# A change to a kernel

A Trainium2 kernel in raw Bass. Each change is traced through the code before it is run; then its result is given, and at the end why.

## The inputs

From the reference program:

~~~python
D_MODEL = 2048
BATCH = 1
SEQ = 256
DEPTH = 1
HEAD_DIM = 128
ATTN_Q_HEADS = 8
ATTN_KV_HEADS = 2
ATTN_GROUP = ATTN_Q_HEADS // ATTN_KV_HEADS
WINDOW = 128
ATTN_BLOCK = 128
ROPE_THETA = 10000.0
RET_HEADS = 8
RET_QK_DIM = 128
RET_V_DIM = 256
RET_CHUNK = 128
PEER_HEADS = 8
PEER_N_KEYS = 128
PEER_N_EXPERTS = PEER_N_KEYS * PEER_N_KEYS
PEER_TOPK = 16
PEER_KEY_DIM = 256
PEER_HALF_DIM = PEER_KEY_DIM // 2
PEER_TOKEN_BLOCK = 128
NORM_EPS = 1e-6
ATTN_Q_W = ATTN_Q_HEADS * HEAD_DIM
ATTN_KV_W = ATTN_KV_HEADS * HEAD_DIM
RET_QK_W = RET_HEADS * RET_QK_DIM
RET_V_W = RET_HEADS * RET_V_DIM
IN_WIDTHS = (ATTN_Q_W, ATTN_KV_W, ATTN_KV_W, RET_QK_W, RET_QK_W, RET_V_W, RET_V_W, D_MODEL, D_MODEL)
IN_WIDTH = ATTN_Q_W + 2 * ATTN_KV_W + 2 * RET_QK_W + 2 * RET_V_W + 2 * D_MODEL
D_MIX = D_MODEL
ATT_HEADS = (D_MIX // 2) // HEAD_DIM
D_ATT = ATT_HEADS * HEAD_DIM
D_RNN = D_MIX - D_ATT
RNN_BLOCKS = 8
RNN_BLOCK = D_RNN // RNN_BLOCKS
CONV_WIDTH = 4
LRU_C = 8.0
def setup_inputs(seed=0):
    out = dict(first_inputs(seed))
    for name, value in second_inputs(seed + 1).items():
        if name != "x":
            out[name + "_2"] = value
    return out
def setup_inputs(seed=0):
    import zlib
    import numpy as np
    out = dict(_drawn_inputs(seed))
    spreads = {}
    factors = {'attn_sinks': 3.276,
     'mix_norm_2': 3.021,
     'b_forget_2': 3.424,
     'q_norm_2': 8.0,
     'k_norm_2': 4.865,
     'b_rec_gate_2': 21.521,
     'b_in_gate_2': 8.0,
     'ple_norm_2': 64.0,
     'ffn_norm_2': 6.499}
    for name, (base, spread) in spreads.items():
        noise = np.random.default_rng([zlib.crc32(name.encode()), seed]).standard_normal(out[name].shape)
        drawn = base * np.exp(spread * noise) if base else spread * noise
        out[name] = __import__('jax').numpy.asarray(drawn.astype(out[name].dtype))
    for name, factor in factors.items():
        out[name] = (out[name] * factor).astype(out[name].dtype)
    return out
~~~

## The kernel

This version passes the check below. Parts that the changes do not touch are left out, as marked.

~~~python
import concourse.bass as bass
from concourse import mybir
from contextlib import ExitStack
P = 128
D = 2048
T2 = 2
KC = D // P
CH = 512
SLOTS = 4
UNIT = 4096
HEADS = 8
HD = 128
# ... lines 13 to 24 left out
QA, KA, VA, QR, KR, VR, GR, P1W = 0, 1024, 1280, 1536, 2560, 3584, 5632, 7680
GATE_A, GATE_R = P1W, P1W + D
Q2, K2, V2, RN2, P2W = 0, 1024, 2048, 3072, 4096
W2_F, W2_RX, W2_RG = 3072, 3080, 4104
UA, UB, UC, UD, UE, UF, UG = 0, 30, 58, 66, 74, 94, 102
QCA, QCB, QCC, QCD, QCE, QCF, QCH = 0, 15, 23, 27, 31, 41, 45
CREDITS = 4
CONST_AT = {}
CONST_W = 0
# ... lines 34 to 42 left out
    after = {6: [("tr", QA, QA, 512)], 7: [("tr", QA + 512, QA + 512, 512)], 8: [("tr", KA, KA, 256)],
             9: [("S", 0)], 10: [("T", 0), ("V", 0), ("S", 1)], 11: [("T", 1), ("V", 1), ("S", 2)],
             12: [("T", 2), ("V", 2), ("S", 3)], 13: [("T", 3), ("V", 3)],
             15: [("tr", QR, QR, 512)], 16: [("tr", QR + 512, QR + 512, 512)],
             17: [("tr", KR, KR, 512)], 18: [("tr", KR + 512, KR + 512, 512)],
             3: [("rope", 0)], 5: [("rope", 1)], 14: [("rope", 2), ("rope", 3)],
# ... lines 49 to 67 left out
def two_blocks(nc, A, consts, out):
    f32, u32 = mybir.dt.float32, mybir.dt.uint32
    ALU, ACT, AX = mybir.AluOpType, mybir.ActivationFunctionType, mybir.AxisListType.X
    AFTER1, AFTER2 = steps_of_first_block(), steps_of_second_block()
    ds = bass.ds
    ctx = ExitStack()
    with ctx:
        def sb(name, shape, dt=f32):
            return ctx.enter_context(nc.sbuf_tensor(name, shape, dt))
        def sem(name):
            return ctx.enter_context(nc.semaphore(name))
        H = sb("H", [P, T2, D])
        XT = sb("XT", [P, T2, D])
        XS = sb("XS", [P, T2, D])
        W = sb("W", [P, SLOTS, UNIT])
        big = sb("big", [P, 19456])
        C = sb("C", [P, CONST_W])
        gains_raw = big[:, 0:256].rearrange("p (a n) -> p a n", a=2)
        GT = sb("GT", [P, 144])
        WR = sb("WR", [P, KC, 36])
# ... lines 88 to 93 stand in the diff
            return C[:, CONST_AT[name][0]:CONST_AT[name][1]]
        ident = const("ident")
        eps, iota = const("eps"), const("iota64")
# ... lines 97 to 103 left out
        P1 = big[:, 0:2 * P1W].rearrange("p (t n) -> p t n", t=2)
        KDEC = big[:, 15360:16384].rearrange("p (h d) -> p h d", h=8)
        IN = big[:, 18432:18944].rearrange("p (b t c) -> p b t c", b=2, t=2)
        KV = big[:, 18944:19456].rearrange("p (b e) -> p b e", b=2)
        QT = big[:, 0:4096].rearrange("p (t n) -> p t n", t=2)
# ... lines 109 to 111 left out
        HN = big[:, 12288:16384].rearrange("p (t n) -> p t n", t=2)
        GROW = big[:, 16384:18432]
# ... lines 114 to 120 left out
        DIAG = big[:, 18944:19456].rearrange("p (b s) -> p b s", b=4)
        PF = big[:, 18432:18944].rearrange("p (a h b) -> p a h b", a=4, h=8)
        P2 = big[:, 0:2 * P2W].rearrange("p (t n) -> p t n", t=2)
# ... lines 124 to 134 left out
        CT = small[:, 384:640]
# ... lines 136 to 139 left out
        XTE = XS[:, :, :].rearrange("p b (k s) -> p b k s", k=KC)
# ... lines 141 to 152 left out
        SELP = big[:, 8256:9280].rearrange("p (t s) -> p t s", t=2)
        iota512 = big[:, 9280:9792]
        PICK = big[:, 10304:10368].rearrange("p (t e) -> p t e", t=2)
# ... lines 156 to 168 left out
        PLACE = big[:, 10944:10948].rearrange("p (q t) -> p q t", q=2)
        WD = big[:, 11264:19456].rearrange("p (e f n) -> p e f n", e=2, f=2)
        WUP = big[:, 11264:15360].rearrange("p (k n) -> p k n", k=2)
        ss, rms, rstd = small[:, 0:2], small[:, 2:4], small[:, 4:6]
        mx, nmx, rs, es, rden = (small[:, 8 + 4 * j:12 + 4 * j] for j in range(5))
        STATS = small[:, 32:128].rearrange("p (g s) -> p g s", g=16)
        MV = small[:, 128:160].rearrange("p (g s) -> p g s", g=16)
# ... lines 176 to 187 left out
        RL = small[:, 32:112].rearrange("p (t e) -> p t e", t=2)
# ... lines 189 to 195 left out
        bank = [ctx.enter_context(nc.psum_tensor(f"bank{i}", [P, CH], f32)) for i in range(8)]
        w_loaded = [sem(f"w_loaded{s}") for s in range(SLOTS)]
        w_used = sem("w_used")
        set_free = sem("set_free")
        x_loaded, c_loaded, g_loaded = sem("x_loaded"), sem("c_loaded"), sem("g_loaded")
# ... lines 201 to 206 stand in the diff
        scored, scores_ready, exp_ready, probs_ready = (
            sem(n) for n in ("scored", "scores_ready", "exp_ready", "probs_ready"))
        probs_turned, probs_kept, attended, attn_kept = (
            sem(n) for n in ("probs_turned", "probs_kept", "attended", "attn_kept"))
# ... lines 211 to 214 left out
        keys_loaded, grow_loaded, hn_ready = sem("keys_loaded"), sem("grow_loaded"), sem("hn_ready")
        keys_turned, keys_kept, peer_scored, s_kept = (
            sem(n) for n in ("keys_turned", "keys_kept", "peer_scored", "s_kept"))
# ... lines 218 to 231 left out
        routed, route_in, route_exp, comb_ready = (
            sem(n) for n in ("routed", "route_in", "route_exp", "comb_ready"))
        ranked, rounds_ready, sel_ready, iota_loaded = (
            sem(n) for n in ("ranked", "rounds_ready", "sel_ready", "iota_loaded"))
        places_ready, packed_mm, packed_act, packed_dve, begin_ready, windows, window_ready = (
            sem(n) for n in ("places_ready", "packed_mm", "packed_act", "packed_dve", "begin_ready", "windows",
                             "window_ready"))
# ... lines 239 to 243 left out
        scat_mm, scat_added, moe_done = (sem(n) for n in ("scat_mm", "scat_added", "moe_done"))
# ... lines 245 to 247 left out
        def unit_count(u):
            return 16 * (u // SLOTS + 1)
# ... lines 250 to 255 left out
        def packed(k):
            return XPA[:, k, 0:PACKED] if k < 7 else XPB[:, k - 7, 0:PACKED]
# ... lines 258 to 270 left out
        def _(sp):
            def load(u, src, i=None, per=0, n=CH):
                if u >= SLOTS:
                    sp.wait_ge(w_used, i * per + (u - SLOTS + 1) if i is not None else u - SLOTS + 1)
                sp.dma_start(slot(u, n), src).then_inc(w_loaded[u % SLOTS], 16)
# ... lines 276 to 285 stand in the diff
                    load(UA + 4 + j, rows(w_in, 8 * (j % 2), 8, i * (2 * CH) + (2 + j // 2) * CH), i, 4)
            for u in (28, 29):
                load(u, rows(w_in, 8 * (u % 2), 8, CH * 14))
# ... lines 289 to 367 left out
            for n in range(4):
                sp.wait_ge(out_ready, n + 1)
                sp.dma_start(out_t[:, :, CH * n:CH * (n + 1)], H[:, :, CH * n:CH * (n + 1)]).then_inc(out_stored, 16)
            sp.wait_ge(out_stored, 64)
        @block.gpsimd
        def _(pool):
            r = 0
            for name in ("attn_norm", "ffn_norm", "mix_norm_2", "ffn_norm_2", "ple_norm_2"):
                pool.dma_start(gains_raw[r:r + 16, 0, :], A[name].rearrange("o (k p) -> (o k) p", p=P)).then_inc(g_loaded, 16)
                r += 16
            pool.dma_start(gains_raw[0:32, 1, :], A["conv_w_2"].rearrange("o c (k p) -> (o c k) p", p=P)).then_inc(g_loaded, 16)
            r = 32
            for name in ("conv_b_2", "b_rec_gate_2", "b_in_gate_2", "lru_lambda_2"):
                pool.dma_start(gains_raw[r:r + 8, 1, :], A[name].rearrange("o (k p) -> (o k) p", p=P)).then_inc(g_loaded, 16)
                r += 8
            pool.dma_start(rowc[:, 0:8], A["attn_sinks"].to_broadcast([P, 8])).then_inc(rows_loaded, 16)
# ... lines 384 to 393 stand in the diff
            pool.wait_ge(hn_ready, 2)
# ... lines 395 to 410 left out
            with pool.Fori(0, n_rounds) as r:
                pool.wait_ge(begin_ready, r + 1)
                pool.sem_inc(windows, 1)
                with pool.Fori(0, PAIRS // 2) as i:
                    for p in range(2):
                        pool.wait_ge(gu_used, r * (2 * PAIRS) + i * 4 + (2 * p + 2))
                        pool.sem_inc(windows, 1)
                        for e in range(2):
# ... lines 419 to 421 left out
                            last = pool.tensor_copy(XTE[:, p, 7:16, cols], XPB[:, :, ds(at, CAP)])
                        last.then_inc(window_ready, 1)
        @block.tensor
        def _(pe):
            turns = 0
# ... lines 427 to 470 stand in the diff
                for c in range(0, n, 256):
                    if turns >= 4:
                        pe.wait_ge(turn_kept, turns - 3)
                    for t in range(T2):
                        for b in range(2):
                            at = src + c + b * P
                            last = pe.transpose(bank[4 + turns % 4][:, (2 * t + b) * P:(2 * t + b + 1) * P],
# ... lines 478 to 525 left out
            def retention(i):
# ... lines 527 to 539 left out
                if i:
# ... lines 541 to 548 left out
                    pe.matmul(o[:, 0:256], IN[:, h % 2, 0, :], P1[:, 0, v:v + 256], start=True, stop=True)
# ... lines 550 to 561 stand in the diff
            for u in range(UB + 28):
# ... lines 563 to 570 stand in the diff
                        q = QCB + 2 * n + j // 2
                        if j % 2 == 0:
                            wait_set(q)
                        unit_natural(u, bank[2 * (q % 2):2 * (q % 2) + 2], xt, 8 * (j % 2), 8, j % 2 == 0, j % 2 == 1)
# ... lines 575 to 584 left out
                for step in AFTER1.get(u, ()):
# ... lines 586 to 593 left out
                        values(step[1])
# ... lines 595 to 607 stand in the diff
            last.then_inc(keys_turned, 1)
            pe.wait_ge(keys_kept, 4)
            pe.wait_ge(set_free, CREDITS + 2 * (QCD + 4))
# ... lines 611 to 630 left out
            for c, (kind, n) in enumerate(CHUNK_E):
                q = QCE + c
                ps = bank[2 * (q % 2):2 * (q % 2) + 2]
                for half in range(2):
                    u = UE + 2 * c + half
                    if half == 0:
                        wait_set(q)
# ... lines 638 to 644 stand in the diff
                            turn(P2, step[1], step[3])
# ... lines 646 to 678 left out
                                      start=False, stop=True).then_inc(cum_done, 1)
# ... lines 680 to 691 stand in the diff
                mm = pe.matmul(bank[5][:, o:o + EXPERTS], tri[:, a:a + P], PICK[:, 0, :], start=True, stop=o == 0)
            pe.matmul(bank[5][:, EXPERTS:2 * EXPERTS], tri[:, 0:P], PICK[:, 1, :], start=False, stop=True)
            for t in range(T2):
                mm = pe.matmul(bank[5][:, 2 * EXPERTS:3 * EXPERTS], tri[:, P:2 * P], PICK[:, t, :],
                               start=t == 0, stop=t == 1)
# ... lines 697 to 702 stand in the diff
                for t in range(T2):
                    mm = pe.matmul(bank[4 + k % 4][:, :], XS[:, t, k * P:(k + 1) * P], SELP[:, t, :],
                                   start=t == 0, stop=t == 1)
                mm.then_inc(packed_mm, 1)
            pe.wait_ge(packed_act, 8)
# ... lines 708 to 716 left out
            with pe.Fori(0, n_rounds) as r:
                with pe.Fori(0, PAIRS // 2) as i:
                    for p in range(2):
# ... lines 720 to 744 left out
                        for n in range(4):
                            for f in range(2):
                                for e in range(2):
                                    lo, hi = e * CAP, (e + 1) * CAP
                                    mm = pe.matmul(bank[4 + n][lo:hi, :], HIDT[:, p, f, lo:hi], WD[:, e, f, n * CH:(n + 1) * CH],
                                                   start=f == 0, stop=f == 1)
# ... lines 751 to 757 stand in the diff
            for n in range(4):
                q = QCH + n
                if n >= 2:
                    pe.wait_ge(out_ready, n - 1)
                for t in range(T2):
                    for k in range(2):
                        mm = pe.matmul(bank[4 + 2 * (n % 2) + t][:, :], PINT[:, t, k * P:(k + 1) * P],
                                       WUP[:, k, n * CH:(n + 1) * CH], start=k == 0, stop=k == 1)
                mm.then_inc(up_done, 1)
                wait_set(q)
                for j in range(2):
                    u = UG + 2 * n + j
# ... lines 770 to 775 stand in the diff
        @block.scalar
        def _(act):
            def root_mean_square(ready, value, done):
                act.wait_ge(ready, value)
                for t in range(T2):
# ... lines 781 to 791 stand in the diff
                for c in range(0, n, 256):
                    act.wait_ge(turned, turns + 1)
                    act.activation(buf[:, :, dst + c:dst + c + 256],
                                   bank[4 + turns % 4][:, :].rearrange("p (t s) -> p t s", t=2), ACT.Copy).then_inc(turn_kept, 1)
# ... lines 796 to 807 left out
            def keep_probs(n):
# ... lines 809 to 811 left out
                for kt in range(nk // P):
                    last = act.activation(pt[:, kt, :], bank[6 + kt][:, :], ACT.Copy)
                    if kt == nk // P - 1:
                        last.then_inc(probs_kept, 1)
            def keep_attended(n):
                buf, cq, _, _, _, _ = att(n)
# ... lines 818 to 834 stand in the diff
                    elif step[0] == "S":
# ... lines 836 to 853 left out
                    elif step[0] == "gate":
                        _, n, which = step
                        act.wait_ge(w_used, u + 1)
                        if n:
                            act.wait_ge(merged, n)
# ... lines 859 to 867 stand in the diff
                    for half in range(2):
                        act.activation(QT[:, :, ds(i * (2 * CH) + (c * CH + half * 256), 256)].rearrange("p t (b n) -> p b t n", b=2),
                                       bank[2 * ((QCD + c) % 2) + half][:, :].rearrange("p (b t s) -> p b t s", b=2, t=2),
                                       ACT.Copy).then_inc(set_free, 1)
            act.wait_ge(keys_turned, 1)
# ... lines 873 to 882 stand in the diff
                act.activation(gates, gates, ACT.Exp).then_inc(gate_exp, 1)
# ... lines 884 to 902 left out
            for c, (kind, n) in enumerate(CHUNK_E):
                q = QCE + c
                for half in range(2):
# ... lines 906 to 918 left out
                    for step in AFTER2.get(2 * c + half, ()):
# ... lines 920 to 936 left out
                        elif step[0] == "lru":
# ... lines 938 to 946 left out
                            act.activation(TMP, TMP, ACT.Sqrt).then_inc(gap_root, 1)
                        elif step[0] == "FC":
                            act.wait_ge(cum_done, 1)
                            act.activation(CT[0:8, :], bank[5][0:8, 0:256], ACT.Copy).then_inc(cum_kept, 1)
                        elif step[0] == "qknorm":
# ... lines 952 to 965 stand in the diff
                with act.Fori(0, PAIRS // 2) as i:
                    for p in range(2):
                        act.wait_ge(gu_used, r * (2 * PAIRS) + i * 4 + (2 * p + 6))
                        act.activation(SIL, bank[2][:, 0:DE], ACT.Silu).then_inc(silu_ready, 1)
                        act.wait_ge(selt_mm, r * PAIRS + i * 2 + (p + 1))
                        act.activation(HS[:, p, :], bank[3][:, :], ACT.Copy).then_inc(selt_kept, 1)
# ... lines 972 to 1003 stand in the diff
# ... lines 1004 to 1014 left out
            def prepare(n):
# ... lines 1016 to 1037 left out
                if n < 4:
                    TT(rden, rs, es, ALU.add)
                    dve.drain()
                    dve.reciprocal(rden, rden)
                else:
                    dve.reciprocal(rden, rs)
# ... lines 1044 to 1057 stand in the diff
                    if step[0] == "rope":
                        which = step[1]
                        at, heads, chunks = ((QA, 8, 2), (KA, 2, 3), (QR, 8, 5), (KR, 8, 7))[which]
                        dve.wait_ge(set_free, CREDITS + 2 * chunks)
                        last = rope(at, heads)
# ... lines 1063 to 1102 left out
                    elif step[0] == "merge":
# ... lines 1104 to 1108 left out
                        for t in range(T2):
                            TT(XSf[:, t * CH:(t + 1) * CH], XSf[:, t * CH:(t + 1) * CH], bank[4 + t][:, :], ALU.mult)
                            TT(XSf[:, (2 + t) * CH:(3 + t) * CH], XSf[:, (2 + t) * CH:(3 + t) * CH], bank[6 + t][:, :], ALU.mult)
                        dve.drain()
# ... lines 1113 to 1130 stand in the diff
                blocks = [(h, q) for h in range(h0, h0 + 2) for q in range(2)]
                dve.wait_ge(s_kept, g + 1)
# ... lines 1133 to 1222 left out
            dve.reciprocal(rstd, rms)
            dve.wait_ge(grow_loaded, 32)
            dve.drain()
# ... lines 1226 to 1232 stand in the diff
            for u in range(20):
                for step in AFTER2.get(u, ()):
# ... lines 1235 to 1296 left out
                    elif step[0] == "qknorm":
# ... lines 1298 to 1313 left out
                        xg = x.rearrange("p t (h d) -> p (t) h d", d=HD)
# ... lines 1315 to 1331 stand in the diff
                for t in range(T2):
                    dve.max(TOPV[:, t, g, :], seen[:, t, :])
                dve.drain()
                for t in range(T2):
# ... lines 1336 to 1412 left out
            dve.tensor_reduce(most, over, AX, ALU.add)
            dve.drain()
            TS(rounds, most, 1.0, None, ALU.add)
            dve.drain()
# ... lines 1417 to 1423 stand in the diff
                    for t in range(T2):
                        TS(SELW[:, buf, t, e * CAP:(e + 1) * CAP], iota, rank[:, t, e0 + e:e0 + e + 1],
# ... lines 1426 to 1457 left out
                dve.sem_inc(begin_ready, 1)
# ... lines 1459 to 1465 stand in the diff
                x = XSf[:, 2 * (n % 2) * CH:2 * (n % 2 + 1) * CH].rearrange("p (t n) -> p t n", t=2)
                for t in range(T2):
# ... lines 1468 to 1517 left out
    consts = nc.dram_tensor("consts", (P, CONST_W + PACKED), mybir.dt.float32, kind="ExternalInput").ap()
# ... lines 1519 to 1522 left out
~~~

## The check

Each version is built for the chip and then run in the instruction-level simulator with its race detector on. The run must end, and the outputs must be finite and agree with the reference within bounds. A version can fail by a data race, a semaphore race, a deadlock, NaN or inf, wrong values, a read of memory that it has not written, or a refusal by the build. The simulator fills memory that was never written with NaN and refuses most reads of bytes that still belong to an earlier tile.

## Change 1, to the kernel above

~~~diff
--- before.py
+++ after.py
@@ -88,6 +88,8 @@
         WF = sb("WF", [P, KC, 8])
         rowc = sb("rowc", [P, 272])
         small = sb("small", [P, 640])
+        parts = sb("parts", [P, T2, 4])
+        GP = sb("GP", [P, KC])
         idx_all = big[:, 4608:4864].bitcast(u32).rearrange("p (t n) -> p t n", t=2)
         gate_all = big[:, 4864:5120].rearrange("p (t n) -> p t n", t=2)
         def const(name):
@@ -201,6 +203,8 @@
         rows_loaded = sem("rows_loaded")
         gt_turned, gt_ready = sem("gt_turned"), sem("gt_ready")
         rms_ready, xs_ready, x_turned = sem("rms_ready"), sem("xs_ready"), sem("x_turned")
+        ident_loaded, rstd_ready, parts_ready, sum_ready = (
+            sem(n) for n in ("ident_loaded", "rstd_ready", "parts_ready", "sum_ready"))
         xt_act, xt_dve = sem("xt_act"), sem("xt_dve")
         roped = sem("roped")
         turned, turn_kept = sem("turned"), sem("turn_kept")
@@ -276,10 +280,12 @@
             def rows(w, k0, k, c, n=CH):
                 return w.rearrange("(k p) n -> p k n", p=P)[:, k0:k0 + k, ds(c, n)]
             w_in, w_ab, w_rb, w_out = A["w_in"][0], A["w_attn_branch"][0], A["w_ret_branch"][0], A["w_out"][0]
+            sp.dma_start(C[:, 0:P], consts[:, 0:P]).then_inc(ident_loaded, 16)
             sp.dma_start(H[:, :, :], A["x"][0].rearrange("(t p) n -> p t n", p=P)).then_inc(x_loaded, 16)
-            sp.dma_start(C[:, :], consts[:, 0:CONST_W]).then_inc(c_loaded, 16)
-            sp.wait_ge(g_loaded, 10 * 16)
-            for u in range(4):
+            sp.wait_ge(g_loaded, 5 * 16)
+            load(0, rows(w_in, 0, 8, 0))
+            sp.dma_start(C[:, P:], consts[:, P:CONST_W]).then_inc(c_loaded, 16)
+            for u in range(1, 4):
                 load(u, rows(w_in, 8 * (u % 2), 8, CH * (u // 2)))
             with sp.Fori(0, 6) as i:
                 for j in range(4):
@@ -384,10 +390,9 @@
             pool.dma_start(rowc[:, 8:16], A["b_forget_2"].to_broadcast([P, 8])).then_inc(rows_loaded, 16)
             pool.dma_start(rowc[:, 16:144], A["q_norm_2"].to_broadcast([P, P])).then_inc(rows_loaded, 16)
             pool.dma_start(rowc[:, 144:272], A["k_norm_2"].to_broadcast([P, P])).then_inc(rows_loaded, 16)
-            pool.dma_start(WR[:, :, 0:4], A["w_router_group_2"][0].rearrange("(p k) n -> p k n", p=P)).then_inc(rows_loaded, 16)
-            pool.dma_start(WR[:, :, 4:36], A["w_router_expert_2"][0].rearrange("(p k) n -> p k n", p=P)).then_inc(rows_loaded, 16)
-            pool.wait_ge(gt_ready, 2)
-            pool.dma_start(GT[:, 48:64], A["ffn_norm_2"].rearrange("o (p k) -> p (o k)", p=P)).then_inc(rows_loaded, 16)
+            pool.dma_start(WR[:, :, 0:4], A["w_router_group_2"][0].rearrange("(k p) n -> p k n", p=P)).then_inc(rows_loaded, 16)
+            pool.dma_start(WR[:, :, 4:36], A["w_router_expert_2"][0].rearrange("(k p) n -> p k n", p=P)).then_inc(rows_loaded, 16)
+            pool.dma_start(GP[:, :], A["ffn_norm_2"].rearrange("o (p k) -> p (o k)", p=P)).then_inc(rows_loaded, 16)
             pool.dma_start(WF[:, :, :], A["w_in_2"][0].rearrange("(k p) n -> p k n", p=P)[:, :, W2_F:W2_F + 8]).then_inc(rows_loaded, 16)
             down_t, up_t = A["peer_expert_down"][0], A["peer_expert_up"][0]
             pool.wait_ge(w_used, UE)
@@ -427,44 +432,67 @@
             def xt(k, t):
                 return XT[:, t, k * P:(k + 1) * P]
             def turn_norm(j):
-                pe.wait_ge(xs_ready, 2 * (j + 1))
+                pe.wait_ge(xs_ready, 2)
                 for k in range(KC):
                     if k >= 4:
                         pe.wait_ge(xt_dve if k % 2 else xt_act, 8 * j + (k - 4) // 2 + 1)
                     for t in range(T2):
                         last = pe.transpose(bank[4 + k % 4][:, t * P:(t + 1) * P], XS[:, t, k * P:(k + 1) * P], ident)
                     last.then_inc(x_turned, 1)
-                pe.wait_ge(xt_act, 8 * (j + 1))
-                pe.wait_ge(xt_dve, 8 * (j + 1))
-            def wait_unit(u, i=None, per=0):
-                pe.wait_ge(w_loaded[u % SLOTS], i * (16 * per // SLOTS) + unit_count(u) if i is not None else unit_count(u))
-            def wait_set(q, i=None):
-                pe.wait_ge(set_free, i * 4 + (2 * q + 2) if i is not None else 2 * q + 2)
-            def unit_natural(u, ps, lhs, k0, kn, first, last_unit, i=None, per=0):
-                wait_unit(u, i, per)
+            def turn_raw(j, ks, banks=4):
+                for k in ks:
+                    if k >= banks:
+                        pe.wait_ge(xt_dve if k % 2 else xt_act, 8 * j + (k - banks) // 2 + 1)
+                    for t in range(T2):
+                        last = pe.transpose(bank[4 + k % banks][:, t * P:(t + 1) * P], H[:, t, k * P:(k + 1) * P], ident)
+                    last.then_inc(x_turned, 1)
+            def wait_xt(j, k):
+                pe.wait_ge(xt_dve if k % 2 else xt_act, 8 * j + k // 2 + 1)
+            def wait_unit(u):
+                pe.wait_ge(w_loaded[u % SLOTS], unit_count(u))
+            def wait_set(q):
+                pe.wait_ge(set_free, 2 * q + 2)
+            def unit_natural(u, ps, lhs, k0, kn, first, last_unit, fresh=None):
+                wait_unit(u)
                 w = slot(u, CH)
                 for t in range(T2):
                     for k in range(kn):
+                        if fresh is not None and t == 0:
+                            wait_xt(fresh, k0 + k)
                         mm = pe.matmul(ps[t][:, :], lhs(k0 + k, t), w[:, k, :],
                                        start=first and k == 0, stop=last_unit and k == kn - 1)
                 mm.then_inc(w_used, 1)
-            def chunk_turned(u, ps, i=None, per=0):
-                wait_unit(u, i, per)
-                wait_unit(u + 1, i, per)
+            def chunk_turned(u, ps, fresh=None):
+                wait_unit(u)
+                wait_unit(u + 1)
                 for b in range(4):
                     o = ps[b // 2][:, (b % 2) * 256:(b % 2 + 1) * 256].rearrange("p (t s) -> p t s", t=2)
                     for k in range(KC):
+                        if fresh is not None and b == 0:
+                            wait_xt(fresh, k)
                         mm = pe.matmul(o, slot(u + k // 8, CH)[:, k % 8, b * P:(b + 1) * P],
                                        XT[:, :, k * P:(k + 1) * P], start=k == 0, stop=k == KC - 1)
                 mm.then_inc(w_used, 2)
-            def square(u0, q0, lhs):
-                with pe.Fori(0, 2) as i:
-                    for c in range(2):
-                        q, u = q0 + c, u0 + 2 * c
-                        wait_set(q, i)
-                        ps = bank[2 * (q % 2):2 * (q % 2) + 2]
-                        for j in range(2):
-                            unit_natural(u + j, ps, lhs, 8 * j, 8, j == 0, j == 1, i, 4)
+            def square(u0, q0, lhs, j, banks):
+                for c in range(4):
+                    q, u = q0 + c, u0 + 2 * c
+                    wait_set(q)
+                    ps = bank[2 * (q % 2):2 * (q % 2) + 2]
+                    unit_natural(u, ps, lhs, 0, 8, True, False)
+                    if c:
+                        pe.wait_ge(set_free, CREDITS + 2 * q)
+                        turn_raw(j, range(4 * c - 4, 4 * c), banks)
+                    unit_natural(u + 1, ps, lhs, 8, 8, False, True)
+                    if c and j == 3:
+                        route(range(4 * c - 4, 4 * c))
+                pe.wait_ge(set_free, CREDITS + 2 * (q0 + 4))
+                turn_raw(j, range(12, KC), banks)
+            def route(ks):
+                for k in ks:
+                    wait_xt(3, k)
+                    for t in range(T2):
+                        mm = pe.matmul(bank[6 + t][:, 0:36], xt(k, t), WR[:, k, :], start=k == 0, stop=k == KC - 1)
+                return mm
             def turn(buf, src, n):
                 nonlocal turns
                 pe.wait_ge(attn_kept, scored_so_far) if scored_so_far else None
@@ -550,12 +578,13 @@
                     pe.matmul(o[:, 256:512], IN[:, h % 2, 1, :], P1[:, 1, v:v + 256], start=True, stop=False)
                     pe.matmul(o[:, 256:512], P1[:, 1, QR + h * P:QR + (h + 1) * P], KV[:, h % 2, :],
                               start=False, stop=True).then_inc(ret_out, 1)
-            pe.wait_ge(c_loaded, 16)
+            pe.wait_ge(ident_loaded, 16)
+            pe.wait_ge(g_loaded, 5 * 16)
+            pe.transpose(bank[2][:, 0:80], gains_raw[0:80, 0, :], ident[0:80, 0:80]).then_inc(gt_turned, 1)
+            pe.wait_ge(x_loaded, 16)
+            turn_raw(0, range(KC))
             pe.wait_ge(g_loaded, 10 * 16)
-            pe.transpose(bank[4][:, 0:80], gains_raw[0:80, 0, :], ident[0:80, 0:80])
-            pe.transpose(bank[5][:, 0:64], gains_raw[0:64, 1, :], ident[0:64, 0:64]).then_inc(gt_turned, 1)
-            pe.wait_ge(gt_ready, 2)
-            turn_norm(0)
+            pe.transpose(bank[3][:, 0:64], gains_raw[0:64, 1, :], ident[0:64, 0:64]).then_inc(gt_turned, 1)
             ready = {QA: (roped, 1), QA + 512: (roped, 1), KA: (roped, 2), QR: (roped, 3), QR + 512: (roped, 3),
                      KR: (roped, 4), KR + 512: (roped, 4), **{GR + 512 * j: (ret_ready, 1) for j in range(4)},
                      **{VR + 512 * j: (merged, j + 1) for j in range(4)}}
@@ -563,8 +592,11 @@
                 if u < UB:
                     if u % 2 == 0:
                         wait_set(u // 2)
+                    if u == 2:
+                        pe.wait_ge(gt_ready, 2)
                     q = u // 2
-                    unit_natural(u, bank[2 * (q % 2):2 * (q % 2) + 2], xt, 8 * (u % 2), 8, u % 2 == 0, u % 2 == 1)
+                    unit_natural(u, bank[2 * (q % 2):2 * (q % 2) + 2], xt, 8 * (u % 2), 8, u % 2 == 0, u % 2 == 1,
+                                 0 if u < 2 else None)
                 else:
                     n, j = (u - UB) // 7, (u - UB) % 7
                     if j < 4:
@@ -595,13 +627,11 @@
                     elif step[0] == "R":
                         retention(step[1])
             pe.wait_ge(turn_kept, turns)
-            square(UC, QCC, lambda k, t: P1[:, t, GR + k * P:GR + (k + 1) * P])
-            turn_norm(1)
-            with pe.Fori(0, 2) as i:
-                for c in range(2):
-                    q, u = QCD + c, UD + 2 * c
-                    wait_set(q, i)
-                    chunk_turned(u, bank[2 * (q % 2):2 * (q % 2) + 2], i, 4)
+            square(UC, QCC, lambda k, t: P1[:, t, GR + k * P:GR + (k + 1) * P], 1, 4)
+            for c in range(4):
+                q, u = QCD + c, UD + 2 * c
+                wait_set(q)
+                chunk_turned(u, bank[2 * (q % 2):2 * (q % 2) + 2], 1 if c == 0 else None)
             pe.wait_ge(keys_loaded, 16)
             for b in range(16):
                 last = pe.transpose(bank[4 + b // 4][:, (b % 4) * P:(b % 4 + 1) * P], KEYS[:, b, :], ident)
@@ -638,7 +668,7 @@
                     if kind in ("q", "k", "v"):
                         unit_natural(u, ps, xt, 8 * half, 8, half == 0, half == 1)
                     elif half == 1:
-                        chunk_turned(u - 1, ps)
+                        chunk_turned(u - 1, ps, 2 if c == 0 else None)
                     for step in AFTER2.get(2 * c + half, ()):
                         if step[0] == "tr":
                             pe.wait_ge(qk_ready, ready2[step[1]])
@@ -680,12 +710,8 @@
             pe.wait_ge(attn_kept, 8)
             pe.wait_ge(rnn_ready, 1)
             square(UF, QCF, lambda k, t: P2[:, t, k * P:(k + 1) * P] if k < 8 else
-                   P2[:, t, RN2 + (k - 8) * P:RN2 + (k - 7) * P])
-            turn_norm(3)
-            for t in range(T2):
-                for k in range(KC):
-                    mm = pe.matmul(bank[4][:, 64 * t:64 * t + 36], xt(k, t), WR[:, k, :], start=k == 0, stop=k == KC - 1)
-            mm.then_inc(routed, 1)
+                   P2[:, t, RN2 + (k - 8) * P:RN2 + (k - 7) * P], 3, 2)
+            route(range(12, KC)).then_inc(routed, 1)
             pe.wait_ge(comb_ready, 1)
             tri = const("tri")
             for o, a in ((0, 0), (EXPERTS, P)):
@@ -697,6 +723,7 @@
             mm.then_inc(ranked, 1)
             pe.wait_ge(set_free, CREDITS + 2 * QCH)
             pe.wait_ge(places_ready, 1)
+            pe.wait_ge(xs_ready, 4)
             for k in range(KC):
                 if k >= 4:
                     pe.wait_ge(packed_dve if k % 2 else packed_act, (k - 4) // 2 + 1)
@@ -751,7 +778,8 @@
                             mm.then_inc(dn_used if n == 3 else y_mm, 1)
             for n in range(4):
                 scatter(n, 1, n_rounds * (2 * PAIRS) + (n // 2 + 1), n_rounds * (8 * PAIRS) + (2 * n + 7))
-            turn_norm(4)
+            pe.wait_ge(moe_done, 1)
+            turn_raw(4, range(KC))
             pe.wait_ge(ple_loaded, 32)
             turn(PIN, 0, 256)
             pe.wait_ge(turn_kept, turns)
@@ -770,6 +798,8 @@
                     wait_unit(u)
                     for t in range(T2):
                         for k in range(8):
+                            if n == 0 and t == 0:
+                                wait_xt(4, 8 * j + k)
                             mm = pe.matmul(bank[2 * (q % 2) + t][:, :], xt(8 * j + k, t), slot(u, CH)[:, k, :],
                                            start=j == 0 and k == 0, stop=j == 1 and k == 7)
                     mm.then_inc(w_used, 1)
@@ -781,11 +811,22 @@
                     act.activation(XS[:, t, :], H[:, t, :], ACT.Square, accum_out=ss[:, t:t + 1])
                 act.drain()
                 act.activation(rms, ss, ACT.Sqrt, scale=1.0 / D, bias=eps).then_inc(done, 1)
-            def keep_norm(j):
-                for k in range(0, KC, 2):
+            def keep_norm(j, k0=0, k1=KC, banks=4):
+                for k in range(k0, k1, 2):
                     act.wait_ge(x_turned, KC * j + k + 1)
-                    act.activation(XT[:, :, k * P:(k + 1) * P], bank[4 + k % 4][:, 0:256].rearrange("p (t s) -> p t s", t=2),
+                    act.activation(XT[:, :, k * P:(k + 1) * P], bank[4 + k % banks][:, 0:256].rearrange("p (t s) -> p t s", t=2),
                                    ACT.Copy, scale=GT[:, 16 * j + k:16 * j + k + 1]).then_inc(xt_act, 1)
+            def keep_square(q0, j, banks):
+                for c in range(4):
+                    keep_norm(j, 4 * c, 4 * c + 4, banks)
+                    act.wait_ge(set_free, CREDITS + 2 * (q0 + c + 1))
+                    for t in range(T2):
+                        last = act.activation(XS[:, t, c * CH:(c + 1) * CH], H[:, t, c * CH:(c + 1) * CH], ACT.Square,
+                                              accum_out=parts[:, t, c:c + 1])
+                last.then_inc(parts_ready, 1)
+                act.wait_ge(sum_ready, parts_of[j])
+                act.activation(rms, ss, ACT.Sqrt, scale=1.0 / D, bias=eps).then_inc(rms_ready, 1)
+            parts_of = {1: 1, 3: 2}
             turns = 0
             def keep_turned(buf, dst, n):
                 nonlocal turns
@@ -818,17 +859,18 @@
                 h0, t, _ = group(n)
                 act.wait_ge(attended, n + 1)
                 act.activation(buf[:, t, cq + h0 * P:cq + h0 * P + CH], bank[4][:, :], ACT.Copy).then_inc(attn_kept, 1)
+            act.wait_ge(gt_ready, 1)
+            keep_norm(0)
             act.wait_ge(c_loaded, 16)
             root_mean_square(x_loaded, 16, rms_ready)
-            act.wait_ge(gt_ready, 2)
-            keep_norm(0)
+            act.wait_ge(rstd_ready, 1)
             for u in range(UB + 28):
                 if u < UB and u % 2:
                     c = u // 2
                     act.wait_ge(w_used, u + 1)
                     for t in range(T2):
                         act.activation(P1[:, t, c * CH:(c + 1) * CH], bank[2 * (c % 2) + t][:, :],
-                                       ACT.Silu if c * CH >= GR else ACT.Copy).then_inc(set_free, 1)
+                                       ACT.Silu if c * CH >= GR else ACT.Copy, scale=rstd[:, t:t + 1]).then_inc(set_free, 1)
                 for step in AFTER1.get(u, ()):
                     if step[0] == "tr":
                         keep_turned(P1, step[2], step[3])
@@ -859,9 +901,8 @@
                         q = QCB + 2 * n + which
                         for t in range(T2):
                             act.activation(XSf[:, (2 * which + t) * CH:(2 * which + t + 1) * CH],
-                                           bank[2 * (q % 2) + t][:, :], ACT.Sigmoid).then_inc(set_free, 1)
-            root_mean_square(set_free, CREDITS + 2 * QCD, rms_ready)
-            keep_norm(1)
+                                           bank[2 * (q % 2) + t][:, :], ACT.Sigmoid, scale=rstd[:, t:t + 1]).then_inc(set_free, 1)
+            keep_square(QCC, 1, 4)
             with act.Fori(0, 2) as i:
                 for c in range(2):
                     act.wait_ge(w_used, i * 4 + (UD + 2 * c + 2))
@@ -873,10 +914,11 @@
             for b in range(4):
                 act.activation(KT[:, 4 * b:4 * b + 4, :], bank[4 + b][:, :].rearrange("p (b n) -> p b n", b=4),
                                ACT.Copy).then_inc(keys_kept, 1)
+            act.wait_ge(rstd_ready, 2)
             for r in range(8):
                 act.wait_ge(peer_scored, r + 1)
                 act.activation(S[:, r // 4, 4 * (r % 4):4 * (r % 4) + 4, :], bank[4 + r % 4][:, :].rearrange("p (b n) -> p b n", b=4),
-                               ACT.Copy).then_inc(s_kept, 1)
+                               ACT.Copy, scale=rstd[:, r // 4:r // 4 + 1]).then_inc(s_kept, 1)
             def gate_exps(g):
                 act.wait_ge(best_ready, g + 1)
                 gates = gate_all[:, g // 4, (g % 4) * BATCH:(g % 4 + 1) * BATCH]
@@ -952,14 +994,17 @@
                             act.wait_ge(hsq_ready, step[1] + 1)
                             act.activation(hrms, hrms, ACT.Sqrt, scale=1.0 / HD, bias=eps).then_inc(hrms_ready, 1)
             act.wait_ge(rows_loaded, 8 * 16)
-            root_mean_square(set_free, CREDITS + 2 * QCH, rms_ready)
-            keep_norm(3)
+            keep_square(QCF, 3, 2)
+            act.wait_ge(rstd_ready, 3)
+            for t in range(T2):
+                act.activation(XS[:, t, :].rearrange("p (k d) -> p k d", k=KC), H[:, t, :].rearrange("p (d k) -> p k d", k=KC),
+                               ACT.Copy, scale=rstd[:, t:t + 1]).then_inc(xs_ready, 1)
             act.wait_ge(route_in, 1)
             act.activation(GEXP, GEXP, ACT.Exp)
             act.activation(RSC[:, :, 0:1], RSC[:, :, 0:1], ACT.Exp).then_inc(route_exp, 1)
             for k in range(0, KC, 2):
                 act.wait_ge(packed_mm, k + 1)
-                act.activation(packed(k), bank[4 + k % 4][:, :], ACT.Copy, scale=GT[:, 48 + k:49 + k]).then_inc(packed_act, 1)
+                act.activation(packed(k), bank[4 + k % 4][:, :], ACT.Copy, scale=GP[:, k:k + 1]).then_inc(packed_act, 1)
             act.wait_ge(rounds_ready, 1)
             n_rounds = act.value_load(rounds[0:1, 0:1], min_val=1, max_val=MAX_ROUNDS)
             with act.Fori(0, n_rounds) as r:
@@ -972,32 +1017,28 @@
                         for n in (0, 2):
                             act.wait_ge(y_mm, r * (3 * PAIRS) + i * 6 + (3 * p + n + 1))
                             act.activation(YS[:, n * CH:(n + 1) * CH], bank[4 + n][:, :], ACT.Copy).then_inc(y_act, 1)
-            root_mean_square(moe_done, 1, rms_ready)
             keep_norm(4)
             keep_turned(PINT, 0, 256)
+            root_mean_square(moe_done, 1, rms_ready)
+            act.wait_ge(rstd_ready, 4)
             for n in range(4):
                 act.wait_ge(w_used, UG + 2 * n + 2)
                 if n >= 2:
                     act.wait_ge(out_ready, n - 1)
                 for t in range(T2):
                     act.activation(XSf[:, (2 * (n % 2) + t) * CH:(2 * (n % 2) + t + 1) * CH],
-                                   bank[2 * ((QCH + n) % 2) + t][:, :], ACT.Sigmoid).then_inc(set_free, 1)
+                                   bank[2 * ((QCH + n) % 2) + t][:, :], ACT.Sigmoid, scale=rstd[:, t:t + 1]).then_inc(set_free, 1)
         @block.vector
         def _(dve):
             TT, TS, STT = dve.tensor_tensor, dve.tensor_scalar, dve.scalar_tensor_tensor
-            def scale_norm(j):
+            def scale_turned(j, k0=0, k1=KC, banks=4):
+                for k in range(k0 + 1, k1, 2):
+                    dve.wait_ge(x_turned, KC * j + k + 1)
+                    TS(XT[:, :, k * P:(k + 1) * P], bank[4 + k % banks][:, 0:256].rearrange("p (t s) -> p t s", t=2),
+                       GT[:, 16 * j + k:16 * j + k + 1], None, ALU.mult).then_inc(xt_dve, 1)
+            def keep_rstd(j):
                 dve.wait_ge(rms_ready, j + 1)
-                dve.reciprocal(rstd, rms)
-                dve.drain()
-                for t in range(T2):
-                    x, o = H[:, t, :], XS[:, t, :]
-                    if j == 3:
-                        x, o = x.rearrange("p (d k) -> p k d", k=KC), o.rearrange("p (k d) -> p k d", k=KC)
-                    TS(o, x, rstd[:, t:t + 1], None, ALU.mult).then_inc(xs_ready, 1)
-                for k in range(1, KC, 2):
-                    dve.wait_ge(x_turned, KC * j + k + 1)
-                    TS(XT[:, :, k * P:(k + 1) * P], bank[4 + k % 4][:, 0:256].rearrange("p (t s) -> p t s", t=2),
-                       GT[:, 16 * j + k:16 * j + k + 1], None, ALU.mult).then_inc(xt_dve, 1)
+                dve.reciprocal(rstd, rms).then_inc(rstd_ready, 1)
             def rope(at, heads):
                 x = P1[:, :, at:at + heads * HD].rearrange("p t (h d) -> p t h d", d=HD)
                 x1, x2 = x[:, :, :, 0:64], x[:, :, :, 64:128]
@@ -1044,14 +1085,14 @@
                 dve.drain()
                 TT(sm[:, :, 0:nk], sm[:, :, 0:nk], rden.unsqueeze(2).to_broadcast([P, 4, nk]), ALU.mult).then_inc(probs_ready, 1)
             dve.sem_inc(set_free, CREDITS)
+            dve.wait_ge(gt_turned, 1)
+            dve.tensor_copy(GT[:, 0:80], bank[2][:, 0:80]).then_inc(gt_ready, 1)
+            dve.drain()
+            scale_turned(0)
+            dve.wait_ge(gt_turned, 2)
+            dve.tensor_copy(GT[:, 80:144], bank[3][:, 0:64]).then_inc(gt_ready, 1)
+            keep_rstd(0)
             dve.wait_ge(c_loaded, 16)
-            dve.wait_ge(g_loaded, 10 * 16)
-            dve.wait_ge(gt_turned, 1)
-            dve.tensor_copy(GT[:, 0:48], bank[4][:, 0:48])
-            dve.tensor_copy(GT[:, 64:80], bank[4][:, 64:80]).then_inc(gt_ready, 1)
-            dve.tensor_copy(GT[:, 80:144], bank[5][:, 0:64]).then_inc(gt_ready, 1)
-            dve.wait_ge(gt_ready, 2)
-            scale_norm(0)
             dve.wait_ge(rows_loaded, 8 * 16)
             for u in range(UB + 28):
                 for step in AFTER1.get(u, ()):
@@ -1113,18 +1154,25 @@
                         m = P1[:, :, VR + n * CH:VR + (n + 1) * CH]
                         TT(m, XSf[:, 0:1024].rearrange("p (t n) -> p t n", t=2),
                            XSf[:, 1024:2048].rearrange("p (t n) -> p t n", t=2), ALU.add).then_inc(merged, 1)
-            def add_square(u0, q0):
-                with dve.Fori(0, 2) as i:
-                    for c in range(2):
-                        dve.wait_ge(w_used, i * 4 + (u0 + 2 * c + 2))
-                        for t in range(T2):
-                            h = H[:, t, ds(i * (2 * CH) + c * CH, CH)]
-                            TT(h, bank[2 * ((q0 + c) % 2) + t][:, :], h, ALU.add).then_inc(set_free, 1)
-            add_square(UC, QCC)
-            scale_norm(1)
+            def add_square(u0, q0, j, banks):
+                for c in range(4):
+                    dve.wait_ge(w_used, u0 + 2 * c + 2)
+                    for t in range(T2):
+                        h = H[:, t, c * CH:(c + 1) * CH]
+                        TT(h, bank[2 * ((q0 + c) % 2) + t][:, :], h, ALU.add).then_inc(set_free, 1)
+                    scale_turned(j, 4 * c, 4 * c + 4, banks)
+            def add_parts():
+                parts_seen[0] += 1
+                dve.wait_ge(parts_ready, parts_seen[0])
+                dve.tensor_reduce(ss, parts[:, :, :], AX, ALU.add).then_inc(sum_ready, 1)
+            parts_seen = [0]
+            add_square(UC, QCC, 1, 4)
+            add_parts()
+            keep_rstd(1)
             dve.wait_ge(grow_loaded, 16)
+            dve.drain()
             for t in range(T2):
-                TT(HN[:, t, :], XS[:, t, :], GROW, ALU.mult).then_inc(hn_ready, 1)
+                STT(HN[:, t, :], H[:, t, :], rstd[:, t:t + 1], GROW, ALU.mult, ALU.mult).then_inc(hn_ready, 1)
             def choose(g):
                 t, h0 = g // 4, 2 * (g % 4)
                 hs = slice(h0, h0 + 2)
@@ -1226,7 +1274,12 @@
             for t in range(T2):
                 STT(H[:, t, :], H[:, t, :], rstd[:, t:t + 1], GROW, ALU.mult, ALU.mult).then_inc(x2_ready, 1)
             dve.wait_ge(x2_ready, 2)
-            scale_norm(2)
+            dve.wait_ge(rms_ready, 3)
+            dve.reciprocal(rstd, rms)
+            dve.drain()
+            for t in range(T2):
+                TS(XS[:, t, :], H[:, t, :], rstd[:, t:t + 1], None, ALU.mult).then_inc(xs_ready, 1)
+            scale_turned(2)
             dve.memset(RX[:, :, 0:4], 0.0)
             dve.memset(CT, 0.0)
             dve.drain()
@@ -1315,17 +1368,20 @@
                         TT(xg, xg, qk_gain[which].unsqueeze(1).unsqueeze(1).to_broadcast([P, 2, 8, HD]), ALU.mult).then_inc(qk_ready, 1)
                     elif step[0] == "S":
                         prepare(step[1])
-            add_square(UF, QCF)
             dve.sem_inc(hid_ready, 1)
             dve.sem_inc(scat_added, 8)
             dve.sem_inc(y_act, 2)
             dve.sem_inc(y_dve, 2)
             dve.memset(RL[:, :, 4:8], LOWEST)
-            scale_norm(3)
+            add_square(UF, QCF, 3, 2)
+            add_parts()
+            dve.wait_ge(rms_ready, 4)
+            dve.reciprocal(rstd, rms).then_inc(rstd_ready, 1)
+            dve.drain()
             dve.wait_ge(routed, 1)
-            logits = bank[4][:, 0:128].rearrange("p (t e) -> p t e", t=2)
-            dve.tensor_copy(RL[:, :, 0:4], logits[:, :, 0:4])
-            dve.tensor_copy(RL[:, :, 8:40], logits[:, :, 4:36])
+            for t in range(T2):
+                TS(RL[:, t, 0:4], bank[6 + t][:, 0:4], rstd[:, t:t + 1], None, ALU.mult)
+                TS(RL[:, t, 8:40], bank[6 + t][:, 4:36], rstd[:, t:t + 1], None, ALU.mult)
             dve.drain()
             for g in range(2):
                 seen = RL[:, :, 0:8] if g == 0 else ML
@@ -1417,7 +1473,7 @@
             dve.sem_inc(rounds_ready, 1)
             for k in range(1, KC, 2):
                 dve.wait_ge(packed_mm, k + 1)
-                TS(packed(k), bank[4 + k % 4][:, :], GT[:, 48 + k:49 + k], None, ALU.mult).then_inc(packed_dve, 1)
+                TS(packed(k), bank[4 + k % 4][:, :], GP[:, k:k + 1], None, ALU.mult).then_inc(packed_dve, 1)
             n_rounds = dve.value_load(rounds[0:1, 0:1], min_val=1, max_val=MAX_ROUNDS)
             def select(buf, rank, weight, e0):
                 for e in range(2):
@@ -1459,7 +1515,8 @@
             add_rows(n_rounds * (8 * PAIRS))
             dve.drain()
             dve.sem_inc(moe_done, 1)
-            scale_norm(4)
+            scale_turned(4)
+            keep_rstd(4)
             for n in range(4):
                 dve.wait_ge(set_free, CREDITS + 2 * (QCH + n + 1))
                 dve.wait_ge(up_done, n + 1)
~~~

### Trace

1. The diff, in order.
- New SBUF tiles `parts` [128,2,4] and `GP` [128,16], 24 fp32 a partition (96 bytes).
- New semaphores `ident_loaded`, `rstd_ready`, `parts_ready`, `sum_ready`.
- SP: the first 128 columns of `C` load first. The `g_loaded` wait goes from 160 to 80, then unit 0, the rest of `C`, and units 1 to 3.
- Pool: the router layout becomes `(k p)`. The permuted `ffn_norm_2` goes to `GP`, without the `gt_ready` wait.
- PE: raw transposes of `H`, per-block `wait_xt`, an unrolled `square`, `route` in banks 6 and 7.
- PE prologue: a `g_loaded` wait for 80, the first gains transpose in bank 2, x transposes, then a wait for 160 and the second gains transpose in bank 3.
- PE later: `chunk_turned(..., 2 if c == 0 else None)`, `xs_ready` 4 before packing, `moe_done` before norm 4.
- ACT: `scale=rstd` on copies, `keep_square` with `parts`, ordered copy of `H` to `XS`, reordered norms 0 and 4.
- DVE: `scale_turned`, `keep_rstd`, `add_parts`, scaled `HN`, scaled logits, `GP` for packing.

2. Norm algebra: is 1/rms applied exactly once? `XT` now holds H times gain. First-block copies and gates carry `scale=rstd`. `QT` is raw and `S` receives `scale=rstd[:, r // 4:r // 4 + 1]`, one scale per token tile. `HN` is H times rstd times `GROW`. Norm 2 keeps a normalised `XS`. The logits multiply by rstd. The last gate carries the scale. Each path has it once.

3. Router layout: formerly `XS` was permuted as `(d k) -> k d` and the weights were `(p k)`. Raw `XT` block k now holds features k*128+p, the weights are `(k p)`, and `GT[:, 48:64]` no longer takes the permuted `ffn_norm_2`. These agree. Packing still uses permuted `XS`, written by ACT, with permuted `GP`. `rows_loaded` still has eight DMAs: 4 rows, 2 router, `GP`, `WF`, matching 128.

4. `rms_ready` must reach 1 to 5 for norms 0 to 4. `keep_square` supplies 2 and 4, `root_mean_square` supplies 1 and 5, and the unchanged second-block site supplies 3. `rstd_ready` gets 1 from `keep_rstd(0)`, 2 from `keep_rstd(1)`, 3 after `rms_ready` 4, and 4 from `keep_rstd(4)`. ACT waits for 1, 2, 3, 4. `xs_ready` is 2 from DVE at norm 2 and 4 after ACT. Counts close.

5. Could the unrolled square deadlock? For UC=58, QCC=23: c=0 runs units 58 and 59. DVE waits `w_used` 60, adds H, and raises `set_free` to 4+48=52. At c=1 PE runs unit 60, waits CREDITS+2*24=52, and turns k=0..3. DVE takes k=1,3 and ACT k=0,2, and unit 61 follows. At c=3 the wait is 56, covering chunk 25, and turns are 8..11. After the loop the wait is CREDITS+2*27=58, covering chunk 26. No cycle appears.

6. Bank reuse with `banks=2`: k=2 uses bank 4 and waits `xt_act` 8*3+1=25, the copy of k=0. k=15 uses bank 5 and waits `xt_dve` 24+6+1=31, the copy of k=13. `route` uses only banks 6 and 7, one accumulation group in each, start at k=0 and stop at k=15. Its last waits are 32 on each side. Different banks, so no collision among these.

7. Does norm 2 lose its waits on `XT`? The trailing waits left `turn_norm`, and only the turned chunk at c=0 has `fresh=2`. `CHUNK_E` is in omitted lines, so which kind is first cannot be established. The added argument fits a turned first chunk, after which all sixteen blocks have been awaited.

8. `GT[:, 80:144]` has no direct ACT wait for `gt_ready` 2. DVE copies it before the reciprocal that raises `rstd_ready` to 1, which ACT awaits. The Trainium skill calls the ScalarE and VectorE queues strict FIFO, and the increment is on the later engine instruction. Bank 2 is protected before unit 2 by `pe.wait_ge(gt_ready, 2)`. The `C` split relies on `ident` occupying columns 0 to 127; its table is in omitted lines.

9. Does `g_loaded` at 80 identify the first five gains? Pool issues `attn_norm`, `ffn_norm`, `mix_norm_2`, `ffn_norm_2`, `ple_norm_2` into `gains_raw[r:r + 16, 0, :]`, each adding 16. With no wait between, it issues `conv_w_2` and four more into `gains_raw[..., 1, :]`, each also adding 16 to `g_loaded`. All ten can be in flight, with a total of 160.

10. The new readers are `sp.wait_ge(g_loaded, 5 * 16)` and PE's `pe.wait_ge(g_loaded, 5 * 16)`, followed by the transpose of `gains_raw[0:80, 0, :]`. Take `ple_norm_2` with 12 of its 16 completions landed: the first five give 76. Four early completions from `conv_w_2` make 80, and the wait opens while rows 64 to 79 are incomplete.

11. The Trainium skill's DMA page says that each DMA's sixteen completions come from engines finishing independently, and warns that two DMAs in flight on one semaphore let a threshold pass early. It also says DMAs are not ordered by sharing a queue. Does something else order them? `ident_loaded` is SP's own DMA and concerns `C` only. Pool has no wait before the sixth gains DMA. Nothing closes this.

12. The former code waited only for 160, the total of all ten, a value that no subset can meet. The PE wait for 160 remains for the second transpose but comes after the first transpose has read its rows. The fault is therefore in the value 80 itself: increments of DMAs six to ten can meet it.

13. Remaining additions: `HN` writes big[12288:16384] after all square reads of `P1`, since `add_square` waited `w_used` 66. `parts` is fully written for four chunks and two tiles before `parts_ready`, then reduced into `ss` before ACT's square root. These close.

14. Weighing: the arithmetic and the square pipeline hold, while the partial wait on `g_loaded` sits at the start and is ambiguous in the program itself, whatever the timing. The underlying unordered read of `gains_raw` is its consequence, but the wait met by different increments is the more direct report. The forecast is a semaphore race at the wait for 80.

Verdict before the run: it fails with a semaphore race (chance of passing: 10 in 100).

### Result

The version failed with a semaphore race.

~~~text
SemaphoreRace: SP (I-55) waits for semaphore $108 g_loaded >= 80, which can be met by Pool (I-573) (incremented it to 16), Pool (I-574) (incremented it to 32), Pool (I-575) (incremented it to 48), Pool (I-576) (incremented it to 64), Pool (I-577) (incremented it to 80) and also by Pool (I-578) (incremented it to 96), Pool (I-579) (incremented it to 112), Pool (I-580) (incremented it to 128), Pool (I-581) (incremented it to 144), Pool (I-582) (incremented it to 160): on hardware the wait may pass after either.
~~~

## Trying a fix

Steps 9 to 12 found it: Pool (I-573) to (I-577) are the five gains DMAs meant by SP (I-55) at `g_loaded` >= 80, and (I-578) to (I-582), up to 160, can fill it too. PE's wait for 80 shares the fault. The second five need their own semaphore. Also, `turn_raw(4, range(KC))` lost its closing waits before `turn(PIN, 0, 256)` reuses a bank.

~~~diff
--- before.py
+++ after.py
@@ -204,6 +204,6 @@
         gt_turned, gt_ready = sem("gt_turned"), sem("gt_ready")
         rms_ready, xs_ready, x_turned = sem("rms_ready"), sem("xs_ready"), sem("x_turned")
-        ident_loaded, rstd_ready, parts_ready, sum_ready = (
-            sem(n) for n in ("ident_loaded", "rstd_ready", "parts_ready", "sum_ready"))
+        ident_loaded, rstd_ready, parts_ready, sum_ready, g2_loaded = (
+            sem(n) for n in ("ident_loaded", "rstd_ready", "parts_ready", "sum_ready", "g2_loaded"))
         xt_act, xt_dve = sem("xt_act"), sem("xt_dve")
         roped = sem("roped")
@@ -382,8 +382,8 @@
                 pool.dma_start(gains_raw[r:r + 16, 0, :], A[name].rearrange("o (k p) -> (o k) p", p=P)).then_inc(g_loaded, 16)
                 r += 16
-            pool.dma_start(gains_raw[0:32, 1, :], A["conv_w_2"].rearrange("o c (k p) -> (o c k) p", p=P)).then_inc(g_loaded, 16)
+            pool.dma_start(gains_raw[0:32, 1, :], A["conv_w_2"].rearrange("o c (k p) -> (o c k) p", p=P)).then_inc(g2_loaded, 16)
             r = 32
             for name in ("conv_b_2", "b_rec_gate_2", "b_in_gate_2", "lru_lambda_2"):
-                pool.dma_start(gains_raw[r:r + 8, 1, :], A[name].rearrange("o (k p) -> (o k) p", p=P)).then_inc(g_loaded, 16)
+                pool.dma_start(gains_raw[r:r + 8, 1, :], A[name].rearrange("o (k p) -> (o k) p", p=P)).then_inc(g2_loaded, 16)
                 r += 8
             pool.dma_start(rowc[:, 0:8], A["attn_sinks"].to_broadcast([P, 8])).then_inc(rows_loaded, 16)
@@ -584,5 +584,5 @@
             pe.wait_ge(x_loaded, 16)
             turn_raw(0, range(KC))
-            pe.wait_ge(g_loaded, 10 * 16)
+            pe.wait_ge(g2_loaded, 5 * 16)
             pe.transpose(bank[3][:, 0:64], gains_raw[0:64, 1, :], ident[0:64, 0:64]).then_inc(gt_turned, 1)
             ready = {QA: (roped, 1), QA + 512: (roped, 1), KA: (roped, 2), QR: (roped, 3), QR + 512: (roped, 3),
@@ -781,4 +781,6 @@
             pe.wait_ge(moe_done, 1)
             turn_raw(4, range(KC))
+            wait_xt(4, KC - 2)
+            wait_xt(4, KC - 1)
             pe.wait_ge(ple_loaded, 32)
             turn(PIN, 0, 256)
~~~

Each gains semaphore now totals exactly 80, so every wait counts all its DMAs. The two added waits ask for 8 * 4 + 7 + 1 = 40 on `xt_act` and `xt_dve`, which `keep_norm(4)` and `scale_turned(4)` reach before anything that needs PE again. One more semaphore is a small risk. The larger risk is a hidden fault: `CHUNK_E` and the scratch tiles in left-out lines decide whether norm 2 and the early writes of `XS` are ordered. Chance of passing: 66 in 100.

The patched version passed the check.

The run confirms that two semaphores, each with a total of 80, cure the race; nothing was run on a chip. The early start on the first five gains is kept. The waits for 40 before `turn(PIN, 0, 256)` close a real gap in the order, but no run tested them alone. They give up the overlap of that turn with the last `XT` copies. The doubt over norm 2 and `XS` rested on left-out lines; the pass settles it for the simulator only.

## Why change 1 failed

The deciding rule is in the message, and the Trainium skill's page on DMA explains it: a threshold below the total of the DMAs in flight on one semaphore does not tell which of them have landed. The old code waited for `10 * 16`, the full total. By that page, PE's early transpose could read unlanded rows on a chip, giving wrong gains; the SP wait only orders loads.

The second fault has its own rule: a PSUM bank may be overwritten only after its readers in the same 32-partition quadrants finish. The two closing waits of the old `turn_norm` gave that order before `turn(PIN, 0, 256)`.

The trace in hindsight. Steps 9 to 12 decided it, and steps 10 and 12 cover the PE wait as well, which the message does not name.

Step 13's "Remaining additions" leaves a place unexamined. The old `turn_norm` ended with `xt_act` and `xt_dve` waits, and `turn_raw(4, range(KC))` has none before `turn(PIN, 0, 256)`, which writes one of banks 4 to 7. A copy of a last block may still be reading there. The patched version adds both waits for 40; the fault was not run alone.

Step 7 (`CHUNK_E`) and step 8 (the column table of `C`) rested on left-out lines; the patched version, which leaves both unchanged, settles them for the simulator.

To carry over. When a change waits on part of a semaphore's total to start early, check that every increment which the wait does not count is ordered after the wait, or after the increments that it counts. When a helper with trailing waits is replaced, check each call for what those waits guarded.
